# A change to a kernel

A Trainium2 kernel in raw Bass. Each change is traced through the code before it is run; then its result is given, and at the end why.

## The inputs

From the reference program:

~~~python
D_MODEL = 1024
BATCH = 1
SEQ = 256
DEPTH = 1
HEAD_DIM = 64
DIFF_WIDTH = D_MODEL // 2
DIFF_V_DIM = 2 * HEAD_DIM
N_DIFF_HEADS = DIFF_WIDTH // DIFF_V_DIM
MOBA_WIDTH = D_MODEL - DIFF_WIDTH
N_MOBA_HEADS = MOBA_WIDTH // HEAD_DIM
MIX_WIDTH = DIFF_WIDTH + MOBA_WIDTH
DQ_COLS = N_DIFF_HEADS * 2 * HEAD_DIM
DK_COLS = N_DIFF_HEADS * 2 * HEAD_DIM
DV_COLS = N_DIFF_HEADS * DIFF_V_DIM
MQ_COLS = N_MOBA_HEADS * HEAD_DIM
MK_COLS = N_MOBA_HEADS * HEAD_DIM
MV_COLS = N_MOBA_HEADS * HEAD_DIM
IN_WIDTH = DQ_COLS + DK_COLS + DV_COLS + MQ_COLS + MK_COLS + MV_COLS
Q_BLOCK = 128
MOBA_Q_BLOCK = 64
MOBA_BLOCK = 256
MOBA_TOPK = 3
N_BUCKETS = 32
MAX_DISTANCE = 128
N_BIAS_HEADS = N_DIFF_HEADS + N_MOBA_HEADS
N_GROUPS = 4
EXPERTS_PER_GROUP = 8
N_EXPERTS = N_GROUPS * EXPERTS_PER_GROUP
EXPERT_TOPK = 2
EXPERT_FF = D_MODEL // 2
EPS = 1e-6
NEG = -1e30
kernel_name = "hymba_diff_moba_hmoe_block"
_drawn_inputs = setup_inputs
def setup_inputs(seed: int = 0) -> dict:
    key = jax.random.key(seed)
    ks = jax.random.split(key, 24)
    f32 = jnp.float32
    nrm = lambda k, shape, s: jax.random.normal(k, shape, f32) * s
    gain = lambda k, shape: 1.0 + 0.05 * jax.random.normal(k, shape, f32)
    d = D_MODEL
    return {
        "x": nrm(ks[0], (BATCH, SEQ, d), 1.0),
        "c": nrm(ks[1], (BATCH, d), 1.0),
        "w_ada": nrm(ks[2], (DEPTH, d, 6 * d), 0.5 * d ** -0.5),
        "b_ada": nrm(ks[3], (DEPTH, 6 * d), 0.01),
        "pre_mix_gain": gain(ks[4], (DEPTH, d)),
        "post_mix_gain": gain(ks[5], (DEPTH, d)),
        "pre_ffn_gain": gain(ks[6], (DEPTH, d)),
        "post_ffn_gain": gain(ks[7], (DEPTH, d)),
        "w_in": nrm(ks[8], (DEPTH, d, IN_WIDTH), d ** -0.5),
        "lambda_q1": nrm(ks[9], (DEPTH, HEAD_DIM), 0.1),
        "lambda_k1": nrm(ks[10], (DEPTH, HEAD_DIM), 0.1),
        "lambda_q2": nrm(ks[11], (DEPTH, HEAD_DIM), 0.1),
        "lambda_k2": nrm(ks[12], (DEPTH, HEAD_DIM), 0.1),
        "diff_head_gain": gain(ks[13], (DEPTH, DIFF_V_DIM)),
        "w_out": nrm(ks[14], (DEPTH, MIX_WIDTH, d), MIX_WIDTH ** -0.5),
        "rel_bias": nrm(ks[15], (N_BUCKETS, N_BIAS_HEADS), 0.5),
        "w_group": nrm(ks[16], (DEPTH, d, N_GROUPS), d ** -0.5),
        "b_group": nrm(ks[17], (DEPTH, N_GROUPS), 0.01),
        "w_expert": nrm(ks[18], (DEPTH, d, N_EXPERTS), d ** -0.5),
        "b_expert": nrm(ks[19], (DEPTH, N_EXPERTS), 0.01),
        "w_gate": nrm(ks[20], (DEPTH, N_EXPERTS, d, EXPERT_FF), d ** -0.5),
        "w_up": nrm(ks[21], (DEPTH, N_EXPERTS, d, EXPERT_FF), d ** -0.5),
        "w_down": nrm(ks[22], (DEPTH, N_EXPERTS, EXPERT_FF, d), EXPERT_FF ** -0.5),
    }
def setup_inputs(seed=0):
    import zlib
    import numpy as np
    out = dict(_drawn_inputs(seed))
    spreads = {}
    factors = {'post_ffn_gain': 4.15,
     'lambda_q1': 8.0,
     'lambda_k1': 2.767,
     'b_group': 3.262,
     'b_expert': 2.959}
    for name, (base, spread) in spreads.items():
        noise = np.random.default_rng([zlib.crc32(name.encode()), seed]).standard_normal(out[name].shape)
        drawn = base * np.exp(spread * noise) if base else spread * noise
        out[name] = jnp.asarray(drawn.astype(out[name].dtype))
    for name, factor in factors.items():
        out[name] = (out[name] * factor).astype(out[name].dtype)
    return out
~~~

## The kernel

This version passes the check below. Parts that the changes do not touch are left out, as marked.

~~~python
import math
from contextlib import ExitStack
import concourse.bass as bass
from concourse import mybir
P = 128
SEQ, D = 256, 1024
TT = SEQ // P
DC = D // P
HEAD = 64
N_DIFF, N_MOBA = 4, 8
N_BIAS = N_DIFF + N_MOBA
PAIRS = N_DIFF + N_MOBA // 2
N_BUCKETS, MAX_DISTANCE = 32, 128
N_GROUPS, PER_GROUP = 4, 8
N_EXPERTS = N_GROUPS * PER_GROUP
# ... lines 16 to 22 left out
UPE = 6
SPLITS = 4
SLOTS = 64
PASSES = SEQ // SLOTS
# ... lines 27 to 33 stand in the diff
        n = 3 if b < 4 else 2
        units += ada2[:n]
        ada2 = ada2[n:]
    return units + [("wout", u, 0) for u in range(4)]
# ... lines 38 to 47 stand in the diff
    return n // RING + 1
def buckets():
    exact = N_BUCKETS // 2
# ... lines 51 to 62 left out
def build(nc, x, c, w_ada, b_ada, pre_mix_gain, post_mix_gain, pre_ffn_gain, post_ffn_gain, w_in,
# ... lines 64 to 68 left out
    with ctx:
        def sb(name, shape, dt=f32, at=ctx):
            return at.enter_context(nc.sbuf_tensor(name, shape, dt))
        def sem(name):
            return ctx.enter_context(nc.semaphore(name))
        W, WL = [], []
        for slot in range(RING):
            with nc.sbuf_tensor(f"W{slot}", [P, UW], f32) as w:
                W.append(w)
            WL.append(sb(f"WL{slot}", [P, UW], f32r))
        X = sb("X", [P, TT, D])
        with nc.sbuf_tensor("Hn", [P, TT, D], f32) as h:
            Hn = h
        HnL = sb("HnL", [P, UW], f32r)
        G2 = sb("G2", [P, D])
        ident = sb("ident", [P, P])
        ones = sb("ones", [P, P])
        ident16 = sb("ident16", [P, P], bf16)
        stack2 = sb("stack2", [P, SLOTS])
# ... lines 88 to 94 stand in the diff
        hgain = sb("hgain", [P, 1])
        wr = sb("wr", [P, DC, N_GROUPS + N_EXPERTS])
        brow = sb("brow", [1, N_GROUPS + N_EXPERTS])
# ... lines 98 to 105 left out
        early = ExitStack()
        toe = sb("toe", [P, N_BIAS, SEQ], at=early)
        S = sb("S", [P, 2, 2, 3 * P], at=early)
# ... lines 109 to 120 stand in the diff
        diag = MOD[:, D:2 * D].rearrange("p (n q) -> p n q", n=N_DIFF * TT)
        WH = sb("WH", [P, SPLITS, UW], f32r)
        H3 = sb("H3", [P, 3, TT, D], bf16)
        GU = sb("GU", [P, 2 * FF])
        XT = sb("XT", [P, DC, 2, SLOTS], f32r)
# ... lines 126 to 131 left out
        OG = sb("OG", [P, 2, TT, 2 * SLOTS])
        ST = sb("ST", [P, 2, SEQ], f32r)
        gcol = sb("gcol", [P, 2])
        junk = W[0][:, 0:D]
        PS = ctx.enter_context(nc.psum_tensor("PS", [P, 8, 512], f32))
        OUT = PS[:, 0:4, :].rearrange("p (t n) f -> p t (n f)", t=TT)
        ACC = PS[:, 4:8, :].rearrange("p (t n) f -> p t (n f)", t=TT)
# ... lines 139 to 150 stand in the diff
        score_mm, score_read, negmax, exp_ready, prob_ready = (sem(n) for n in ("score_mm", "score_read", "negmax", "exp_ready", "prob_ready"))
        pt_mm, pt_ready, pv_mm, y_ready = (sem(n) for n in ("pt_mm", "pt_ready", "pv_mm", "y_ready"))
        sq_mm, rms_ready, inv_rms, diag_ready, rms_mm, ydiff_ready = (
            sem(n) for n in ("sq_mm", "rms_ready", "inv_rms", "diag_ready", "rms_mm", "ydiff_ready"))
        out_mm, x2_ready, logit_mm, dve_step = (sem(n) for n in ("out_mm", "x2_ready", "logit_mm", "dve_step"))
        group_sub, group_exp, pair_sub, pair_exp = (sem(n) for n in ("group_sub", "group_exp", "pair_sub", "pair_exp"))
        routed, pos_mm, placed = (sem(n) for n in ("routed", "pos_mm", "placed"))
        hi_ready, lo_ready, split_used = sem("hi_ready"), sem("lo_ready"), sem("split_used")
        onehot_ready, prep_mm, gather_mm, scatT_ready, xt_ready = (
            sem(n) for n in ("onehot_ready", "prep_mm", "gather_mm", "scatT_ready", "xt_ready"))
        gu_read, gt_mm, silu_ready, hid_step, hid_ready = (
            sem(n) for n in ("gu_read", "gt_mm", "silu_ready", "hid_step", "hid_ready"))
        zero_ready, xh_ready, part_ready, rest_ready, h3_ready = (
            sem(n) for n in ("zero_ready", "xh_ready", "part_ready", "rest_ready", "h3_ready"))
        yh_ready, yl_ready, scat_mm = sem("yh_ready"), sem("yl_ready"), sem("scat_mm")
        cur_ready, pass_shift, final_row, stored = sem("cur_ready"), sem("pass_shift"), sem("final_row"), sem("stored")
# ... lines 167 to 177 stand in the diff
                pair(i)
            pair(LAST_PAIR)
        def all_passes(eng, one_pass):
            one_pass(0)
            most = eng.value_load(maxcnt[0:1, 0:1], min_val=0, max_val=SEQ)
# ... lines 183 to 213 left out
        def _(sp):
            def load(n, source):
                k = source.shape[1]
# ... lines 217 to 224 stand in the diff
                    sp.wait_ge(win_used, 2 * (a + 1))
                else:
                    sp.wait_ge(out_mm, TT)
            for n, (kind, a, b) in enumerate(UNITS):
                if n >= RING:
# ... lines 230 to 236 stand in the diff
                else:
                    load(n, w_out[0].rearrange("(h k p) n -> h p k n", h=4, p=P)[a])
            def stream(p):
                first = N_EXPERTS * p * UPE
# ... lines 241 to 267 left out
            for part in range(2 * TT):
                t, cols = part // 2, slice(part % 2 * 512, part % 2 * 512 + 512)
                sp.wait_ge(final_row, part + 1)
                sp.dma_start(out_v[:, t, cols], Hn[:, t, cols]).then_inc(stored, 16)
            sp.wait_ge(stored, 16 * 2 * TT)
        @block.gpsimd
        def _(pool):
            nc.gpsimd.memset(ones[:], 1.0).then_inc(pool_step, 1)
            nc.gpsimd.memset(epsb[:], EPS).then_inc(consts, 1)
# ... lines 277 to 284 stand in the diff
                           allow_small_or_imprecise_dtypes=True).then_inc(consts, 1)
            nc.gpsimd.iota(num32[:], pattern=[[0, TT], [1, N_EXPERTS]], base=-64, channel_multiplier=0,
                           allow_small_or_imprecise_dtypes=True).then_inc(consts, 1)
            nc.gpsimd.memset(MOD[:, 2 * D:], 0.0).then_inc(rest_zero, 1)
            nc.gpsimd.memset(line[:], NEG).then_inc(pool_step, 1)
            pool.wait_ge(pool_step, 2)
# ... lines 291 to 302 stand in the diff
            nc.gpsimd.tensor_tensor(stack2[:], ident[:, 0:SLOTS], ident[:, SLOTS:P], ALU.add).then_inc(consts, 1)
            pool.wait_ge(inv_rms, 1)
            n = N_DIFF * TT
            nc.gpsimd.tensor_tensor(diag, ident[:].rearrange("p (o q) -> p o q", o=1).to_broadcast([P, n, P]),
# ... lines 307 to 317 stand in the diff
            def prepare(e, buf, m, n):
                pool.wait_ge(cur_ready, m)
                if not isinstance(n, int) or n:
                    pool.wait_ge(onehot_ready, n * (2 * TT))
                column(e + 1, 1 - buf)
                for t in range(TT):
                    nc.gpsimd.tensor_scalar(OH[:, buf, t, :], slot_no[:], cur[:, buf, 0, t:t + 1], None,
                                            ALU.is_equal).then_inc(onehot_ready, 1)
# ... lines 326 to 328 left out
            def one_pass(p):
                at = (N_EXPERTS + 1) * p
# ... lines 331 to 339 left out
                with pool.Fori(1, N_EXPERTS // 2) as i:
                    for odd in (0, 1):
                        n = experts_before(i, odd, p)
                        pool.wait_ge(prep_mm, n - 1)
                        prepare(i * 2 + odd, odd, i * 2 + (odd + 1 + at), n)
            all_passes(pool, one_pass)
        @block.scalar
        def _(act):
# ... lines 348 to 363 stand in the diff
                nc.scalar.activation(st[:, n:n + 1], st[:, n:n + 1], ACT.Sqrt, bias=epsb[:], scale=1.0 / D).then_inc(stat_std, 1)
            act.wait_ge(x_in, 16)
# ... lines 366 to 382 stand in the diff
                bank = PS[:, projection_bank(b, h), :]
                if b in (2, 5):
# ... lines 385 to 391 stand in the diff
                for m in range(2):
                    for t, cols in ((0, slice(0, P)), (1, slice(P, 3 * P))):
                        col = 16 + 8 * (g % 2) + 2 * t + m
                        nc.scalar.activation(S[:, g % 2, m, cols], S[:, g % 2, m, cols], ACT.Exp,
                                             bias=st[:, col:col + 1],
                                             accum_out=st[:, col + 4:col + 5]).then_inc(exp_ready, 1)
# ... lines 398 to 409 left out
            with nc.allow_non_contiguous_dma(reason="small columns"):
# ... lines 411 to 414 left out
                act.dma_start(gain[:, 2, :], broadcast(pre_ffn_gain, D)).then_inc(gain_in, 16)
                act.dma_start(G2[:], broadcast(post_ffn_gain, D)).then_inc(gain_in, 16)
                act.dma_start(wr[:, :, 0:N_GROUPS], w_group[0].rearrange("(k p) n -> p k n", p=P)).then_inc(router_in, 16)
                act.dma_start(wr[:, :, N_GROUPS:], w_expert[0].rearrange("(k p) n -> p k n", p=P)).then_inc(router_in, 16)
                act.dma_start(brow[:, 0:N_GROUPS], b_group).then_inc(router_in, 16)
                act.dma_start(brow[:, N_GROUPS:], b_expert).then_inc(router_in, 16)
            projection(0)
# ... lines 422 to 429 stand in the diff
            nc.scalar.activation(st[:, 10:12], st[:, 8:10], ACT.Exp).then_inc(lam_exp, 1)
            exps(0)
            for j in range(6):
                projection(6 + j)
# ... lines 434 to 441 left out
            for g in range(N_DIFF, PAIRS):
# ... lines 443 to 447 left out
                if g == 4:
                    act.wait_ge(sq_mm, 1)
                    nc.scalar.activation(st[:, 56:64], PS[:, 7, 0:N_DIFF * TT], ACT.Sqrt, bias=epsb[:],
                                         scale=1.0 / (2 * HEAD)).then_inc(rms_ready, 1)
                part = g - 2
                act.wait_ge(mod_mm, part - 1)
                into = MOD[:, part * D:(part + 1) * D]
                if part == 4:
                    nc.scalar.activation(into, PS[:, 0:2, :].rearrange("p b f -> p (b f)"), ACT.Identity,
                                         bias=ones[:, 0:1]).then_inc(mod_row, 1)
                else:
                    nc.scalar.copy(into, PS[:, 0:2, :].rearrange("p b f -> p (b f)")).then_inc(mod_row, 1)
                outputs(g)
            nc.scalar.activation(st[:, 14:15], epsb[:], ACT.Sqrt).then_inc(warm, 1)
            act.wait_ge(pv_mm, PAIRS)
            act.wait_ge(gained, 3)
            for u in range(SPLITS):
                act.wait_ge(unit_in[ring_slot(0, u)], 16 * uses_of(BASE + u))
# ... lines 466 to 472 stand in the diff
                act.wait_ge(out_mm, t + 1)
                root_mean(2 + 2 * t, OUT[:, t, :], sq)
                if t:
                    h2_transposed(0)
                act.wait_ge(x2_ready, t + 1)
                root_mean(3 + 2 * t, X[:, t, :], sq)
# ... lines 479 to 490 left out
            def one_pass(p):
# ... lines 492 to 540 left out
                end = N_EXPERTS * (p + 1)
# ... lines 542 to 550 left out
        def _(dve):
            steps = [0]
            def link(ins):
                steps[0] += 1
                ins.then_inc(dve_step, 1)
                dve.wait_ge(dve_step, steps[0])
            def ada(n):
                _, a, k = ADA_ORDER[n]
                at = UNIT_AT[ADA_ORDER[n]]
                dve.wait_ge(unit_in[slot_of(at)], 16 * uses_of(at))
                if n:
                    dve.wait_ge(ada_used, n)
                m = MOD[:, a * UW:(a + 1) * UW]
# ... lines 564 to 592 stand in the diff
            nc.vector.tensor_reduce(st[:, 8:10], lams[:, 0:2, :], AX.X, ALU.add).then_inc(lam_sum, 1)
            dve.wait_ge(lam_exp, 1)
            link(nc.vector.tensor_tensor(st[:, 12:13], st[:, 11:12], st[:, 10:11], ALU.subtract))
# ... lines 596 to 610 stand in the diff
                    nc.vector.tensor_tensor(S[:, g % 2, :, cols], PS[:, 2:4, cols], bias, ALU.add).then_inc(score_read, 1)
                for t, cols in ((0, slice(0, P)), (1, slice(P, 3 * P))):
                    dve.wait_ge(score_read, 2 * g + 1 + t)
                    nc.vector.tensor_reduce(st[:, s0 + 2 * t:s0 + 2 * t + 2], S[:, g % 2, :, cols], AX.X, ALU.max,
                                            negate=True).then_inc(negmax, 1)
            def probabilities(g):
# ... lines 617 to 623 left out
                for t, cols in ((0, slice(0, P)), (1, slice(P, 3 * P))):
                    for m in range(2):
                        e = S[:, g % 2, m, cols]
                        r = st[:, inv + 2 * t + m:inv + 2 * t + m + 1]
                        if g < N_DIFF and m == 1:
                            r = st[:, 40 + t:41 + t]
                        ins = nc.vector.tensor_scalar(e, e, r, None, ALU.mult)
                        if g >= N_DIFF:
                            ins.then_inc(prob_ready, 1)
                        elif m == 1:
                            link(ins)
                    if g < N_DIFF:
# ... lines 636 to 651 stand in the diff
            nc.vector.reciprocal(st[:, 56:64], st[:, 56:64]).then_inc(inv_rms, 1)
            def scale_diff(half):
                dve.wait_ge(rms_mm, half + 1)
                yd = qkT[:, 2 * half:2 * half + 2, :].rearrange("p h t -> p (h t)")
                nc.vector.scalar_tensor_tensor(yd, yd, hgain[:], PS[:, 7, :], ALU.mult, ALU.mult).then_inc(ydiff_ready, 1)
# ... lines 657 to 666 left out
            for t in range(TT):
# ... lines 668 to 672 left out
                nc.vector.scalar_tensor_tensor(X[:, t, :], Hn[:, t, :], st[:, 48 + n:49 + n], X[:, t, :],
                                               ALU.mult, ALU.add).then_inc(x2_ready, 1)
                dve.wait_ge(x2_ready, t + 1)
                link(nc.vector.tensor_tensor(Hn[:, t, :], X[:, t, :], MOD[:, 4 * D:5 * D], ALU.mult))
                inverse(n + 1)
                dve.wait_ge(stat_inv, n + 2)
                nc.vector.scalar_tensor_tensor(Hn[:, t, :], Hn[:, t, :], st[:, 49 + n:50 + n], MOD[:, 3 * D:4 * D],
# ... lines 680 to 686 stand in the diff
            L = logits[:]
            G, E = L[:, :, 0:N_GROUPS], L[:, :, N_GROUPS:]
            g4 = lambda k: rt[:, k, :, 0:N_GROUPS]
            def spread(v, n):
                return v.rearrange("p (t o) -> p t o", o=1).to_broadcast([P, TT, n])
# ... lines 692 to 788 left out
            for t in range(TT):
# ... lines 790 to 792 left out
                dve.wait_ge(stat_inv, 7 + t)
                for half in range(2):
                    cols = slice(half * 512, half * 512 + 512)
                    nc.vector.scalar_tensor_tensor(Hn[:, t, cols], Hn[:, t, cols], st[:, 54 + t:55 + t], X[:, t, cols],
                                                   ALU.mult, ALU.add).then_inc(final_row, 1)
        @block.tensor
        def _(pe):
# ... lines 800 to 823 stand in the diff
                    for k in range(4):
# ... lines 825 to 841 stand in the diff
                if b >= 2:
                    pe.wait_ge(proj_ready, 2 * (b - (2 if b == 2 else 1)) + half + 1)
                w = [W[slot_of(UNIT_AT["win", b, k // 4])][:, (k % 4) * 512:(k % 4 + 1) * 512] for k in range(DC)]
                bank = projection_bank(b, half)
                if b in (2, 5):
                    for k in range(DC):
                        last = nc.tensor.matmul(PS[:, bank, :], hT[:, k, half * P:(half + 1) * P], w[k],
                                                start=(k == 0), stop=(k == DC - 1))
                else:
                    for s in range(2):
                        c0 = (2 * half + s) * P
                        for k in range(DC):
                            last = nc.tensor.matmul(PS[:, bank, s * SEQ:(s + 1) * SEQ], w[k][:, c0:c0 + P], hT[:, k, :],
                                                    start=(k == 0), stop=(k == DC - 1))
                last.then_inc(win_used, 1)
            def score(g):
# ... lines 858 to 864 left out
                for t in range(TT):
                    for m in range(2):
                        half = slice(64 * m, 64 * m + 64)
                        last = nc.tensor.matmul(PS[:, 2 + m, (0 if t == 0 else P):(P if t == 0 else 3 * P)],
# ... lines 869 to 871 left out
            def transpose_probabilities(g):
# ... lines 873 to 875 left out
                for m in range(1 if g < N_DIFF else 2):
                    for n in range(3):
                        last = nc.tensor.transpose(PS[:, 4 + m, n * P:(n + 1) * P], S[:, g % 2, m, n * P:(n + 1) * P], ident[:])
                last.then_inc(pt_mm, 1)
            def weigh_values(g):
# ... lines 881 to 887 left out
                bank = value_bank(g)
                if g < N_DIFF:
                    jobs = [(0, slice(0, P), Hn[:, 0, g * P:(g + 1) * P], Hn[:, 1, g * P:(g + 1) * P])]
                else:
                    jobs = []
                    for m in range(2):
                        c0 = 512 + (2 * (g - N_DIFF) + m) * HEAD
                        jobs.append((m, slice(64 * m, 64 * m + 64), Hn[:, 0, c0:c0 + HEAD], Hn[:, 1, c0:c0 + HEAD]))
                for m, rows, v0, v1 in jobs:
                    nc.tensor.matmul(PS[rows, bank, 0:SEQ], v0, PT[:, m, 0:SEQ], start=True, stop=False)
# ... lines 898 to 908 stand in the diff
                    pe.wait_ge(diag_ready, 1)
                else:
# ... lines 911 to 922 stand in the diff
            for j in range(6):
                projection(3 + j // 2, j % 2)
                if j < N_DIFF - 1:
# ... lines 926 to 935 left out
            for n in range(N_DIFF * TT):
                last = nc.tensor.matmul(PS[:, 7, n:n + 1], sq[:, n * P:(n + 1) * P], ones[:, 0:1], start=True, stop=True)
# ... lines 938 to 952 left out
            def project_out(t, rows, begin, end):
                for k in rows:
                    arrived(("wout", k // 2, 0))
                    for half in range(2):
                        wo = W[slot_of(UNIT_AT["wout", k // 2, 0])][:, (k % 2) * D + half * 512:(k % 2) * D + half * 512 + 512]
                        last = nc.tensor.matmul(PS[:, 2 * t + half, :], qkT[:, output_chunk(k), t * P:(t + 1) * P], wo,
                                                start=(begin and k == rows[0]), stop=(end and k == rows[-1]))
                if end:
                    last.then_inc(out_mm, 1)
            pe.wait_ge(ydiff_ready, 2)
# ... lines 963 to 969 stand in the diff
            project_out(1, [4, 5, 6, 7], False, True)
# ... lines 971 to 977 stand in the diff
                last = nc.tensor.matmul(lg, ones[0:1, :], brow[0:1, :], start=False, stop=True)
            last.then_inc(logit_mm, 1)
# ... lines 980 to 983 left out
            nc.tensor.matmul(PS[:, 1, E:2 * E], ones[:], m0, start=True, stop=False)
# ... lines 985 to 992 left out
            def one_pass(p):
                def gather(n, buf, turn):
# ... lines 995 to 997 left out
                    for k in range(DC):
                        for t in range(TT):
                            for part in range(3):
                                last = nc.tensor.matmul(PS[:, 2, k * SLOTS:(k + 1) * SLOTS], H3[:, part, t, k * P:(k + 1) * P],
# ... lines 1002 to 1004 left out
                def transpose_gate_up(n):
                    pe.wait_ge(gu_read, n + 1)
                    for q in range(2 * FC):
                        last = nc.tensor.matmul(PS[:, 0, q * SLOTS:(q + 1) * SLOTS], GU[:, q * P:(q + 1) * P], stack2[:],
                                                start=True, stop=True)
                    last.then_inc(gt_mm, 1)
                def prepare(n, buf):
# ... lines 1012 to 1014 left out
                    for t in range(TT):
                        last = nc.tensor.matmul(PS[:, 1, SEQ:SEQ + 1], OG[:, buf, t, :], ones[:, 0:1],
                                                start=(t == 0), stop=(t == TT - 1))
                    last.then_inc(prep_mm, 1)
                def scatter(n, buf):
                    for y, ready in ((YH, yh_ready), (YL, yl_ready)):
                        pe.wait_ge(ready, n + 1)
                        for t in range(TT):
                            for half in range(2):
                                last = nc.tensor.matmul(PS[:, 4 + 2 * t + half, :], ST[:, buf, t * P:(t + 1) * P],
# ... lines 1025 to 1093 left out
~~~

## The check

Each version is built for the chip and then run in the instruction-level simulator with its race detector on. The run must end, and the outputs must be finite and agree with the reference within bounds. A version can fail by a data race, a semaphore race, a deadlock, NaN or inf, wrong values, a read of memory that it has not written, or a refusal by the build. The simulator fills memory that was never written with NaN and refuses most reads of bytes that still belong to an earlier tile.

## Change 1, to the kernel above

~~~diff
--- before.py
+++ after.py
@@ -27,7 +27,7 @@
 LAST_PAIR = N_EXPERTS // 2 - 1
 SPARE = UPE + 3
 def prologue_units():
-    units = [("ada", 0, k) for k in range(DC)]
+    units = [("first", part, j) for part in (1, 0) for j in range(DC // 2)]
     ada2 = [("ada", a, k) for a in (1, 2) for k in range(DC)]
     for b in range(6):
         units += [("win", b, 0), ("win", b, 1)]
@@ -38,10 +38,7 @@
 UNITS = prologue_units()
 BASE = len(UNITS)
 UNIT_AT = {u: n for n, u in enumerate(UNITS)}
-def on_tensor(unit):
-    return unit[0] == "ada" and unit[1] == 0 and unit[2] % 2 == 1
-ADA_ORDER = [u for u in UNITS if u[0] == "ada" and not on_tensor(u)]
-FIRST_ADA = DC // 2
+ADA_ORDER = [u for u in UNITS if u[0] == "ada"]
 def slot_of(n):
     return n % RING
 def uses_of(n):
@@ -88,7 +85,9 @@
         before = sb("before", [P, P])
         slot_no = sb("slot_no", [P, 2 * SLOTS])
         num32 = sb("num32", [P, TT, N_EXPERTS])
-        cT = sb("cT", [P, DC])
+        gcols = sb("gcols", [P, DC])
+        scol = sb("scol", [P, DC])
+        shcol = sb("shcol", [P, DC])
         cS = sb("cS", [P, DC])
         st = sb("st", [P, 64])
         epsb = sb("epsb", [P, 1])
@@ -109,12 +108,11 @@
         PT = sb("PT", [P, 2, 3 * P], at=early)
         tabT = sb("tabT", [N_BIAS, N_BUCKETS], at=early)
         line = sb("line", [N_BIAS, 3 * P], at=early)
-        flip = sb("flip", [P, P], at=early)
         gain = sb("gain", [P, 3, D], at=early)
         qkT = sb("qkT", [P, 16, SEQ], at=early)
         hT = sb("hT", [P, DC, SEQ], at=early)
         MOD = sb("MOD", [P, 6 * D], at=early)
-        cSb = PT[:].rearrange("p m n -> p (m n)")[:, 256:768].rearrange("p (k m) -> p k m", m=P)
+        cR, gainR = PT[0:DC, 1, 0:P], PT[0:DC, 1, P:2 * P]
         lams = PT[:, 0, 0:4 * HEAD].rearrange("p (n d) -> p n d", n=4)
         early.close()
         sq = MOD[:, 0:D]
@@ -139,12 +137,15 @@
         line_dram = nc.dram_tensor("line_dram", [N_BIAS, 3 * P], f32).ap()
         unit_in = [sem(f"unit_in{s}") for s in range(RING)]
         spare_in = sem("spare_in")
-        ada_used, ada_mm, win_used, cs_ready = sem("ada_used"), sem("ada_mm"), sem("win_used"), sem("cs_ready")
+        ada_used, first_used, win_used = sem("ada_used"), sem("first_used"), sem("win_used")
+        c_mm, gain_mm, gcol_ready, scale_mm, scale_ready, shift_mm, shift_ready, hT_act, hT_dve = (
+            sem(n) for n in ("c_mm", "gain_mm", "gcol_ready", "scale_mm", "scale_ready", "shift_mm", "shift_ready", "hT_act", "hT_dve"))
+        xT_mm = sem("xT_mm")
         c_in, x_in, ada_b_in, ada_b_rest, pre_gain_in, gain_in, tab_in, lam_in = (
             sem(n) for n in ("c_in", "x_in", "ada_b_in", "ada_b_rest", "pre_gain_in", "gain_in", "tab_in", "lam_in"))
         router_in, hgain_in, line_out, toe_in = (sem(n) for n in ("router_in", "hgain_in", "line_out", "toe_in"))
         mod_zero, rest_zero, consts, table_set, pool_step = (sem(n) for n in ("mod_zero", "rest_zero", "consts", "table_set", "pool_step"))
-        c_silu, toe_mm, toe_ready, mod_mm, mod_row = (sem(n) for n in ("c_silu", "toe_mm", "toe_ready", "mod_mm", "mod_row"))
+        c_silu, mod_mm, mod_row = (sem(n) for n in ("c_silu", "mod_mm", "mod_row"))
         stat_sq, stat_std, stat_inv = sem("stat_sq"), sem("stat_std"), sem("stat_inv")
         h_ready, hT_mm, hT_ready = sem("h_ready"), sem("hT_mm"), sem("hT_ready")
         proj_ready, lam_sum, lam_exp, lam_ready = (sem(n) for n in ("proj_ready", "lam_sum", "lam_exp", "lam_ready"))
@@ -167,11 +168,17 @@
         gained, warm = sem("gained"), sem("warm")
         block = ctx.enter_context(nc.Block())
         def projection_bank(b, half):
-            return 2 * (b % 2) + half if b < 3 else half
+            return 4 + half if b == 1 else half
         def value_bank(g):
             return 6 + g % 2 if g < N_DIFF else 6
         def output_chunk(g):
             return g if g < N_DIFF else 4 + g
+        CHUNKS = 4
+        def first_done(part, j):
+            before_shift = DC
+            if part == 1:
+                return 2 * (j + 1)
+            return before_shift + 2 * (j + 1) + (CHUNKS - 1 if j == DC // 2 - 1 else 0)
         def by_pairs(eng, pair):
             pair(0)
             with eng.Fori(1, LAST_PAIR) as i:
@@ -217,8 +224,8 @@
                 sp.dma_start(W[slot_of(n)][:].rearrange("p (k f) -> p k f", k=k), source).then_inc(unit_in[slot_of(n)], 16)
             def wait_reader(n):
                 kind, a, b = UNITS[n]
-                if on_tensor(UNITS[n]):
-                    sp.wait_ge(ada_mm, b // 2 + 1)
+                if kind == "first":
+                    sp.wait_ge(first_used, first_done(a, b))
                 elif kind == "ada":
                     sp.wait_ge(ada_used, ADA_ORDER.index(UNITS[n]) + 1)
                 elif kind == "win":
@@ -230,7 +237,9 @@
                     wait_reader(n - RING)
                 elif n >= AHEAD:
                     sp.wait_ge(unit_in[n - AHEAD], 16)
-                if kind == "ada":
+                if kind == "first":
+                    load(n, w_ada[0].rearrange("(j two p) f -> j p two f", two=2, p=P)[b][:, :, a * D:(a + 1) * D])
+                elif kind == "ada":
                     load(n, w_ada[0, b * P:(b + 1) * P, a * UW:(a + 1) * UW].rearrange("p (k f) -> p k f", k=1))
                 elif kind == "win":
                     load(n, w_in[0].rearrange("(h k p) n -> h p k n", h=2, p=P)[b][:, :, a * 512:(a + 1) * 512])
@@ -277,8 +286,6 @@
             pool.wait_ge(pool_step, 1)
             nc.gpsimd.affine_select(out=ident[:], in_=ones[:], compare_op=ALU.is_equal, fill=0.0, base=0,
                                     pattern=[[-1, P]], channel_multiplier=1).then_inc(consts, 1)
-            nc.gpsimd.affine_select(out=flip[:], in_=ones[:], compare_op=ALU.is_equal, fill=0.0, base=1 - P,
-                                    pattern=[[1, P]], channel_multiplier=1).then_inc(consts, 1)
             nc.gpsimd.affine_select(out=before[:], in_=ones[:], compare_op=ALU.is_gt, fill=0.0, base=0,
                                     pattern=[[1, P]], channel_multiplier=-1).then_inc(consts, 1)
             nc.gpsimd.iota(slot_no[:], pattern=[[0, 2], [1, SLOTS]], base=0, channel_multiplier=0,
@@ -291,12 +298,12 @@
             pool.wait_ge(tab_in, 16)
             spread = buckets()
             for lo, hi, b in spread:
-                nc.gpsimd.tensor_scalar(line[:, 255 - hi:256 - lo], ones[0:N_BIAS, 0:1].to_broadcast([N_BIAS, hi - lo + 1]),
+                nc.gpsimd.tensor_scalar(line[:, P - 1 + lo:P + hi], ones[0:N_BIAS, 0:1].to_broadcast([N_BIAS, hi - lo + 1]),
                                         tabT[:, b:b + 1], None, ALU.mult).then_inc(table_set, 1)
             pool.wait_ge(table_set, len(spread))
             pool.dma_start(line_dram, line[:]).then_inc(line_out, 16)
             pool.wait_ge(line_out, 16)
-            pool.wait_ge(unit_in[DC - 2], 16)
+            pool.wait_ge(unit_in[slot_of(UNIT_AT["win", 0, 1])], 16)
             pool.dma_start(toe[:], bass.AP(line_dram.tensor, 0, [[1, P], [3 * P, N_BIAS], [1, SEQ]])).then_inc(toe_in, 16)
             pool.wait_ge(consts, 2)
             nc.gpsimd.tensor_copy(ident16[:], ident[:]).then_inc(consts, 1)
@@ -307,11 +314,11 @@
                                     st[:, 56:56 + n].rearrange("p (n o) -> p n o", o=1).to_broadcast([P, n, P]),
                                     ALU.mult).then_inc(diag_ready, 1)
             pool.wait_ge(gain_in, 48)
-            pool.wait_ge(mod_row, 2)
+            pool.wait_ge(mod_row, 1)
             nc.gpsimd.tensor_tensor(MOD[:, 2 * D:3 * D], MOD[:, 2 * D:3 * D], gain[:, 1, :], ALU.mult).then_inc(gained, 1)
+            pool.wait_ge(mod_row, 3)
+            nc.gpsimd.tensor_tensor(MOD[:, 4 * D:5 * D], MOD[:, 4 * D:5 * D], gain[:, 2, :], ALU.mult).then_inc(gained, 1)
             pool.wait_ge(mod_row, 4)
-            nc.gpsimd.tensor_tensor(MOD[:, 4 * D:5 * D], MOD[:, 4 * D:5 * D], gain[:, 2, :], ALU.mult).then_inc(gained, 1)
-            pool.wait_ge(mod_row, 5)
             nc.gpsimd.tensor_tensor(G2[:], G2[:], MOD[:, 5 * D:], ALU.mult).then_inc(gained, 1)
             def column(e, buf):
                 nc.gpsimd.tensor_copy(cur[:, buf, :, :], PG[:, bass.ds(e, 1), :, :].rearrange("p e a t -> p (e a) t")).then_inc(cur_ready, 1)
@@ -348,16 +355,18 @@
             def broadcast(row, n):
                 return bass.AP(row.tensor, row.offset, [[0, P], [1, n]])
             with nc.allow_non_contiguous_dma(reason="small columns"):
-                act.dma_start(cT[:], c.rearrange("b (k p) -> p (b k)", p=P)).then_inc(c_in, 16)
-                act.dma_start(tabT[:], rel_bias.rearrange("b h -> h b")).then_inc(tab_in, 16)
+                act.dma_start(cR, c.rearrange("b (k p) -> (b k) p", p=P)).then_inc(c_in, 16)
+                act.dma_start(gainR, pre_mix_gain.rearrange("b (k p) -> (b k) p", p=P)).then_inc(pre_gain_in, 16)
+                act.dma_start(X[:], x[0].rearrange("(t p) d -> p t d", p=P)).then_inc(x_in, 16)
                 act.wait_ge(mod_zero, 1)
                 act.dma_start(MOD[0:1, 0:2 * D], b_ada[:, 0:2 * D]).then_inc(ada_b_in, 16)
-                act.dma_start(X[:], x[0].rearrange("(t p) d -> p t d", p=P)).then_inc(x_in, 16)
-                act.dma_start(gain[:, 0, :], broadcast(pre_mix_gain, D)).then_inc(pre_gain_in, 16)
-                act.wait_ge(c_in, 16)
-                nc.scalar.activation(cS[:], cT[:], ACT.Silu).then_inc(c_silu, 1)
+                act.dma_start(tabT[:], rel_bias.rearrange("b h -> h b")).then_inc(tab_in, 16)
                 act.wait_ge(rest_zero, 1)
                 act.dma_start(MOD[0:1, 2 * D:], b_ada[:, 2 * D:]).then_inc(ada_b_rest, 16)
+                act.wait_ge(c_mm, 1)
+                nc.scalar.activation(cS[:], PS[:, 0, 0:DC], ACT.Silu).then_inc(c_silu, 1)
+                act.wait_ge(gain_mm, 1)
+                nc.scalar.copy(gcols[:], PS[:, 1, 0:DC]).then_inc(gcol_ready, 1)
             def root_mean(n, source, squares):
                 nc.scalar.activation(squares, source, ACT.Square, accum_out=st[:, n:n + 1]).then_inc(stat_sq, 1)
                 act.wait_ge(stat_sq, n + 1)
@@ -366,17 +375,18 @@
             act.wait_ge(consts, 1)
             for t in range(TT):
                 root_mean(t, X[:, t, :], Hn[:, t, :])
-            act.wait_ge(ada_mm, DC // 2)
-            nc.scalar.copy(MOD[:, 0:D], PS[:, 0:2, :].rearrange("p b f -> p (b f)")).then_inc(mod_row, 1)
-            def bias_matrix(b):
-                act.wait_ge(toe_mm, b + 1)
-                nc.scalar.copy(toe[:, 2 * b:2 * b + 2, :], PS[:, 4 + b % 4, :].rearrange("p (h j) -> p h j", h=2)).then_inc(toe_ready, 1)
-            for b in range(4):
-                bias_matrix(b)
-            for g in range(4):
-                act.wait_ge(hT_mm, g + 1)
-                nc.scalar.copy(hT[:, 4 * (g % 2):4 * (g % 2) + 4, (g // 2) * P:(g // 2 + 1) * P],
-                               PS[:, 4 + g, :].rearrange("p (k t) -> p k t", k=4)).then_inc(hT_ready, 1)
+            for t in range(TT):
+                act.wait_ge(stat_inv, t + 1)
+                nc.scalar.mul(Hn[:, t, :], X[:, t, :], st[:, 48 + t:49 + t]).then_inc(h_ready, 1)
+            act.wait_ge(xT_mm, 2 * TT)
+            act.wait_ge(scale_ready, 1)
+            for chunk in (0, 2):
+                act.wait_ge(shift_mm, chunk + 1)
+                nc.scalar.copy(shcol[:, 2 * chunk:2 * chunk + 2], PS[:, chunk, 0:2]).then_inc(shift_ready, 1)
+                act.wait_ge(shift_ready, chunk // 2 + 1)
+                for k in (2 * chunk, 2 * chunk + 1):
+                    nc.scalar.activation(hT[:, k, :], PS[:, 4 + chunk, (k % 2) * SEQ:(k % 2 + 1) * SEQ], ACT.Identity,
+                                         bias=shcol[:, k:k + 1], scale=scol[:, k:k + 1]).then_inc(hT_act, 1)
             def projection(half):
                 b, h = half // 2, half % 2
                 act.wait_ge(win_used, half + 1)
@@ -385,7 +395,8 @@
                     nc.scalar.copy(Hn[:, h, (b // 3) * 512:(b // 3) * 512 + 512], bank).then_inc(proj_ready, 1)
                 else:
                     chunk = {0: 0, 1: 4, 3: 8, 4: 12}[b] + 2 * h
-                    nc.scalar.mul(qkT[:, chunk:chunk + 2, :], bank.rearrange("p (s t) -> p s t", t=SEQ),
+                    bank = PS[:, 2 * h:2 * h + 2, 0:SEQ] if b == 0 else bank.rearrange("p (s t) -> p s t", t=SEQ)
+                    nc.scalar.mul(qkT[:, chunk:chunk + 2, :], bank,
                                   HEAD ** -0.5 if b in (0, 3) else 1.0).then_inc(proj_ready, 1)
             def exps(g):
                 act.wait_ge(negmax, 2 * (g + 1))
@@ -422,8 +433,6 @@
             projection(1)
             projection(2)
             projection(3)
-            for b in (4, 5):
-                bias_matrix(b)
             projection(4)
             projection(5)
             act.wait_ge(lam_sum, 1)
@@ -466,7 +475,7 @@
                 nc.scalar.copy(WH[:, u, :], W[ring_slot(0, u)][:]).then_inc(hi_ready, 1)
             def h2_transposed(t):
                 for g in (2 * t, 2 * t + 1):
-                    act.wait_ge(hT_mm, 4 + g + 1)
+                    act.wait_ge(hT_mm, g + 1)
                     nc.scalar.copy(hT[:, 4 * (g % 2):4 * (g % 2) + 4, t * P:(t + 1) * P],
                                    PS[:, 4 + g, :].rearrange("p (k t) -> p k t", k=4)).then_inc(hT_ready, 1)
             for t in range(TT):
@@ -564,29 +573,43 @@
                 nc.vector.scalar_tensor_tensor(m, W[slot_of(at)][:, :], cS[:, k:k + 1], m,
                                                ALU.mult, ALU.add).then_inc(ada_used, 1)
             nc.vector.memset(MOD[:, 0:2 * D], 0.0).then_inc(mod_zero, 1)
+            first_ops = [0]
+            def first(part, k, begin, end):
+                at = UNIT_AT["first", part, k // 2]
+                dve.wait_ge(unit_in[slot_of(at)], 16)
+                if first_ops[0]:
+                    dve.wait_ge(first_used, first_ops[0])
+                m = MOD[:, part * D + begin:part * D + end]
+                first_ops[0] += 1
+                nc.vector.scalar_tensor_tensor(m, W[slot_of(at)][:, (k % 2) * D + begin:(k % 2) * D + end], cS[:, k:k + 1], m,
+                                               ALU.mult, ALU.add).then_inc(first_used, 1)
             dve.wait_ge(c_silu, 1)
-            nc.vector.tensor_copy(cSb, cS[:].rearrange("p (k two) -> p k two", two=2)[:, :, 1:2].to_broadcast([P, DC // 2, P])).then_inc(cs_ready, 1)
             dve.wait_ge(ada_b_in, 16)
-            for n in range(FIRST_ADA):
-                ada(n)
+            for k in range(DC):
+                first(1, k, 0, D)
             def inverse(n):
                 dve.wait_ge(stat_std, n + 1)
                 nc.vector.reciprocal(st[:, 48 + n:49 + n], st[:, n:n + 1]).then_inc(stat_inv, 1)
-            def modulate(t, scale, shift, n):
-                dve.wait_ge(stat_inv, n + 1)
-                link(nc.vector.scalar_tensor_tensor(Hn[:, t, :], X[:, t, :], st[:, 48 + n:49 + n], scale, ALU.mult, ALU.mult))
-                nc.vector.tensor_tensor(Hn[:, t, :], Hn[:, t, :], shift, ALU.add).then_inc(h_ready, 1)
             inverse(0)
             inverse(1)
-            dve.wait_ge(pre_gain_in, 16)
-            dve.wait_ge(ada_mm, DC // 2)
-            link(nc.vector.scalar_tensor_tensor(MOD[:, D:2 * D], PS[:, 2:4, :].rearrange("p b f -> p (b f)"), 1.0, gain[:, 0, :],
-                                                ALU.add, ALU.mult))
-            dve.wait_ge(mod_row, 1)
-            for t in range(TT):
-                modulate(t, MOD[:, D:2 * D], MOD[:, 0:D], t)
+            first(0, 0, 0, D)
+            first(0, 1, 0, D)
+            dve.wait_ge(scale_mm, 1)
+            dve.wait_ge(gcol_ready, 1)
+            nc.vector.scalar_tensor_tensor(scol[:], PS[:, 2, 0:DC], 1.0, gcols[:], ALU.add, ALU.mult).then_inc(scale_ready, 1)
+            for k in range(2, DC - 1):
+                first(0, k, 0, D)
+            for chunk in range(CHUNKS):
+                first(0, DC - 1, chunk * (D // CHUNKS), (chunk + 1) * (D // CHUNKS))
+            dve.wait_ge(xT_mm, 2 * TT)
+            for chunk in (1, 3):
+                dve.wait_ge(shift_mm, chunk + 1)
+                link(nc.vector.tensor_copy(shcol[:, 2 * chunk:2 * chunk + 2], PS[:, chunk, 0:2]))
+                for k in (2 * chunk, 2 * chunk + 1):
+                    nc.vector.tensor_scalar(hT[:, k, :], PS[:, 4 + chunk, (k % 2) * SEQ:(k % 2 + 1) * SEQ],
+                                            scol[:, k:k + 1], shcol[:, k:k + 1], ALU.mult, ALU.add).then_inc(hT_dve, 1)
             dve.wait_ge(ada_b_rest, 16)
-            for n in range(FIRST_ADA, FIRST_ADA + 9):
+            for n in range(9):
                 ada(n)
             dve.wait_ge(lam_in, 64)
             link(nc.vector.tensor_tensor(lams[:, 0:2, :], lams[:, 0:2, :], lams[:, 2:4, :], ALU.mult))
@@ -596,15 +619,15 @@
             link(nc.vector.tensor_scalar(st[:, 13:14], st[:, 12:13], -LAMBDA_INIT, None, ALU.add))
             dve.wait_ge(hgain_in, 16)
             link(nc.vector.tensor_scalar(hgain[:], hgain[:], 1.0 - LAMBDA_INIT, None, ALU.mult))
-            dve.wait_ge(toe_ready, 6)
+            dve.wait_ge(toe_in, 16)
             def scores(g):
                 if g >= 2:
                     dve.wait_ge(pt_mm, g - 1)
                 dve.wait_ge(score_mm, g + 1)
                 s0 = 16 + 8 * (g % 2)
-                for t, cols, j in ((0, slice(0, P), slice(P, 2 * P)), (1, slice(P, 3 * P), slice(0, 2 * P))):
+                for t, cols, j in ((0, slice(0, P), slice(P - 1, None, -1)), (1, slice(P, 3 * P), slice(2 * P - 1, None, -1))):
                     if g < N_DIFF:
-                        bias = toe[:, g:g + 1, j].to_broadcast([P, 2, j.stop - j.start])
+                        bias = toe[:, g:g + 1, j].to_broadcast([P, 2, cols.stop - cols.start])
                     else:
                         h = N_DIFF + 2 * (g - N_DIFF)
                         bias = toe[:, h:h + 2, j]
@@ -636,16 +659,16 @@
                         nc.vector.tensor_tensor(S[:, g % 2, 0, cols], S[:, g % 2, 0, cols], S[:, g % 2, 1, cols],
                                                 ALU.add).then_inc(prob_ready, 2)
             scores(0)
-            ada(FIRST_ADA + 9)
+            ada(9)
             probabilities(0)
             for g in range(1, 5):
                 if g == 1:
-                    ada(FIRST_ADA + 10)
+                    ada(10)
                 scores(g)
-                ada(FIRST_ADA + 10 + g)
+                ada(10 + g)
                 probabilities(g)
             scores(5)
-            ada(FIRST_ADA + 15)
+            ada(15)
             scores(6)
             probabilities(5)
             dve.wait_ge(rms_ready, 1)
@@ -680,7 +703,7 @@
                                                ALU.mult, ALU.add).then_inc(h_ready, 1)
             nc.vector.memset(GU[:, 0:256], 0.0).then_inc(zero_ready, 1)
             for t in range(TT):
-                dve.wait_ge(hT_mm, 4 + 2 * (t + 1))
+                dve.wait_ge(hT_mm, 2 * (t + 1))
                 dve.wait_ge(part_ready, t + 1)
                 nc.vector.tensor_tensor(Hn[:, t, :], Hn[:, t, :], H3[:, 0, t, :], ALU.subtract).then_inc(rest_ready, 1)
             R = [rt[:, k, :, :] for k in range(10)]
@@ -800,24 +823,18 @@
             def arrived(unit):
                 at = UNIT_AT[unit]
                 pe.wait_ge(unit_in[slot_of(at)], 16 * uses_of(at))
-            pe.wait_ge(consts, 6)
+            pe.wait_ge(consts, 5)
             def sum_rows(parts, first_bank):
                 for b, part in enumerate(parts):
                     last = nc.tensor.matmul(PS[:, first_bank + b, :], ones[:], part, start=True, stop=True)
                 last.then_inc(mod_mm, 1)
             def mod_parts(a):
                 return [MOD[:, a * D + 512 * b:a * D + 512 * b + 512] for b in range(2)]
-            pe.wait_ge(cs_ready, 1)
-            for i in range(DC // 2):
-                if i == DC // 2 - 1:
-                    pe.wait_ge(ada_used, FIRST_ADA)
-                    for b, part in enumerate(mod_parts(0) + mod_parts(1)):
-                        nc.tensor.matmul(PS[:, b, :], ones[:], part, start=False, stop=False)
-                arrived(("ada", 0, 2 * i + 1))
-                for b in range(4):
-                    last = nc.tensor.matmul(PS[:, b, :], cSb[:, i, :], W[slot_of(UNIT_AT["ada", 0, 2 * i + 1])][:, b * 512:(b + 1) * 512],
-                                            start=(i == 0), stop=(i == DC // 2 - 1))
-                last.then_inc(ada_mm, 1)
+            def column(out, rows, gate):
+                pe.wait_ge(gate, 16)
+                return nc.tensor.matmul(out, rows, ident[0:DC, 0:DC], start=True, stop=True)
+            column(PS[:, 0, 0:DC], cR, c_in).then_inc(c_mm, 1)
+            column(PS[:, 1, 0:DC], gainR, pre_gain_in).then_inc(gain_mm, 1)
             def transpose_h(t, before_h, bank):
                 pe.wait_ge(h_ready, before_h + t + 1)
                 for half in range(2):
@@ -825,17 +842,41 @@
                         last = nc.tensor.transpose(PS[:, bank + 2 * t + half, k * P:(k + 1) * P],
                                                    Hn[:, t, (4 * half + k) * P:(4 * half + k + 1) * P], ident[:])
                     last.then_inc(hT_mm, 1)
-            def flip_bias(b):
-                if b == 0:
-                    pe.wait_ge(toe_in, 16)
-                nc.tensor.matmul(PS[:, 4 + b % 4, :], flip[:], toe[:, 2 * b:2 * b + 2, :].rearrange("p h j -> p (h j)"),
-                                 start=True, stop=True).then_inc(toe_mm, 1)
-            for b in range(4):
-                flip_bias(b)
+            def add_rows(out, part, k):
+                return nc.tensor.matmul(out, MOD[:, part * D + k * P:part * D + (k + 1) * P], ones[:, 0:1], start=True, stop=True)
+            pe.wait_ge(first_used, DC)
+            pe.wait_ge(gcol_ready, 1)
+            for k in range(DC):
+                last = add_rows(PS[:, 2, k:k + 1], 1, k)
+            last.then_inc(scale_mm, 1)
             for t in range(TT):
-                pe.wait_ge(toe_ready, 2 * (t + 1))
-                transpose_h(t, 0, 4)
-            pe.wait_ge(hT_ready, 4)
+                pe.wait_ge(h_ready, t + 1)
+                for half in range(2):
+                    for k in range(4 * half, 4 * half + 4):
+                        last = nc.tensor.transpose(PS[:, 4 + k // 2, (k % 2) * SEQ + t * P:(k % 2) * SEQ + (t + 1) * P],
+                                                   Hn[:, t, k * P:(k + 1) * P], ident[:])
+                    last.then_inc(xT_mm, 1)
+            pe.wait_ge(scale_ready, 1)
+            for chunk in range(CHUNKS):
+                pe.wait_ge(first_used, first_done(0, DC // 2 - 1) - (CHUNKS - 1 - chunk))
+                for j in range(2):
+                    last = add_rows(PS[:, chunk, j:j + 1], 0, 2 * chunk + j)
+                last.then_inc(shift_mm, 1)
+            def first_projection():
+                for upper in range(2):
+                    arrived(("win", 0, upper))
+                    w = W[slot_of(UNIT_AT["win", 0, upper])]
+                    for s in range(2 * TT):
+                        if s >= 2 and not upper:
+                            pe.wait_ge(hT_dve if s % 2 else hT_act, 4)
+                        for k in range(4 * upper, 4 * upper + 4):
+                            if s == 0 and k % 2 == 0:
+                                pe.wait_ge(hT_dve if k % 4 else hT_act, 2 * (k // 4) + 2)
+                            c0 = (k % 4) * 512 + s * P
+                            last = nc.tensor.matmul(PS[:, s, 0:SEQ], w[:, c0:c0 + P], hT[:, k, :],
+                                                    start=(k == 0), stop=(k == DC - 1))
+                        if upper and s % 2:
+                            last.then_inc(win_used, 1)
             def projection(b, half):
                 arrived(("win", b, 0))
                 arrived(("win", b, 1))
@@ -898,11 +939,11 @@
                     last = nc.tensor.matmul(PS[rows, bank, P:SEQ], v1, PT[:, m, SEQ:3 * P], start=False, stop=True)
                 last.then_inc(pv_mm, 1)
             def sum_part(a):
-                pe.wait_ge(ada_used, FIRST_ADA + DC * (a // 2))
+                pe.wait_ge(ada_used, DC * (a // 2))
                 if a == 2:
                     pe.wait_ge(proj_ready, 12)
                 else:
-                    pe.wait_ge(mod_row, a - 1)
+                    pe.wait_ge(mod_row, a - 2)
                 sum_rows(mod_parts(a), 0)
             def spread_inverse(half):
                 if half == 0:
@@ -911,12 +952,9 @@
                     pe.wait_ge(ydiff_ready, half)
                 nc.tensor.matmul(PS[:, 7, :], ones[:], diag[:, 4 * half:4 * half + 4, :].rearrange("p n q -> p (n q)"),
                                  start=True, stop=True).then_inc(rms_mm, 1)
-            projection(0, 0)
-            projection(0, 1)
+            first_projection()
             projection(1, 0)
             projection(1, 1)
-            for b in (4, 5):
-                flip_bias(b)
             projection(2, 0)
             projection(2, 1)
             score(0)
@@ -963,7 +1001,7 @@
             pe.wait_ge(score_read, 2 * PAIRS)
             project_out(1, [0, 1, 2, 3], True, False)
             weigh_values(7)
-            pe.wait_ge(mod_row, 5)
+            pe.wait_ge(mod_row, 4)
             project_out(0, [0, 1, 2, 3], True, False)
             pe.wait_ge(y_ready, N_DIFF + PAIRS)
             project_out(0, [4, 5, 6, 7], False, True)
@@ -971,7 +1009,7 @@
             pe.wait_ge(router_in, 64)
             for t in range(TT):
                 transpose_h(t, 2, 4)
-                pe.wait_ge(hT_ready, 4 + 2 * (t + 1))
+                pe.wait_ge(hT_ready, 2 * (t + 1))
                 lg = PS[:, 0, t * 36:(t + 1) * 36]
                 for k in range(DC):
                     nc.tensor.matmul(lg, hT[:, k, t * P:(t + 1) * P], wr[:, k, :], start=(k == 0), stop=False)
~~~

### Trace

1. Inventory, in diff order.
 - `prologue_units`: eight "first" units (part 1 then part 0, j 0..3) replace the eight "ada",0 units.
 - `ADA_ORDER` holds 16 units; `FIRST_ADA` and `on_tensor` go.
 - New SBUF: `gcols`, `scol`, `shcol`; `cT` and `flip` go; `cR`, `gainR` lie in `PT` row 1.
 - Semaphores: about seven more.
 - `projection_bank`: b=1 moves to banks 4, 5; `first_done` is new.
 - SP: waits and loads for "first".
 - Pool: one `consts` increment less, `line` reversed, the toe gate moved, `mod_row` counts down by one.
 - ACT: DMA order, silu and gain from PSUM, x scaled on ACT, half of `hT`; `bias_matrix` gone.
 - DVE: `first`, `scol`, other half of `hT`, reversed toe slices.
 - PE: `column`, `add_rows`, x transposes, `first_projection`; renumbered waits.

2. Loads. `(j two p) f -> j p two f` at [b], columns a*D..(a+1)*D, is [128, 2, 1024], and `load` views W as k=2 by 1024: 2048 columns, equal to UW. `first` reads `(k % 2) * D + begin`, which is the right k block. It waits for a flat 16, not `uses_of`. Would units 0..7 ever be a slot's second use? Only if RING were below 8. The RING line is left out; the old `unit_in[DC - 2]` shows at least 7, and `SPARE = UPE + 3`, which is 9, suggests a larger ring. Left there.

3. `first_used` by hand. Part 1: k=0..7 gives 1..8. Part 0: k=0..6 gives 9..15, then four chunks give 16..19. `first_done(1,0)`=2, `first_done(1,3)`=8, `first_done(0,0)`=10, `first_done(0,2)`=14, `first_done(0,3)`=8+8+3=19. Each equals the last reader of its unit. Every accumulation waits for the previous count, so the read-modify-write on MOD is ordered.

4. `consts`. Increments now: epsb, ident, before, slot_no, num32, making 5; then ident16 and stack2. `pe.wait_ge(consts, 5)` is met by exactly the first five, since ident16 follows them. A wait for 8 in left-out code would hang, as the total falls from 8 to 7; no printed line has one.

5. Start-up cycle? ACT issues cR, gainR and X, waits `mod_zero` (DVE's first instruction) and `rest_zero` (Pool, before its `tab_in` wait), then `c_mm`. PE needs only `consts` 5 and `c_in`. DVE waits `c_silu` and `ada_b_in`, both fed by ACT without DVE's help. No cycle. `column`: lhsT [8,128], rhs ident[0:8,0:8], output [128,8]: legal, and K sits on partitions 0..7 on both sides. `cR` and `gainR` take flat columns 384..639 of PT, `lams` 0..255: disjoint.

6. Banks 0..3 before the projection. Bank 0: c column, read by ACT before `c_silu`. Bank 1: gain column, read before `gcol_ready`. Bank 2: scale columns, written after `gcol_ready`, read by DVE up to `scale_ready`. The shift matmuls follow `pe.wait_ge(scale_ready, 1)`, so banks 0, 1, 2 have no live reader; bank 3 is new. Chunk c waits 16+c and sums MOD columns 256c..256c+255, just finished. Each `start=True` clears a bank's bits but not its data, as the Trainium skill's PSUM page says, and no group here accumulates, so neighbouring columns survive.

7. x path. ACT squares into Hn, DVE `inverse` raises `stat_inv`, ACT scales X into Hn and raises `h_ready` 1, 2. `xT_mm` counts 2 halves by 2 tiles, so 4. Column placement (k%2)*256+t*128 in bank 4+k//2 matches the readers. ACT reads banks 4 and 6, DVE 5 and 7, after all four transposing increments; no engine shares a bank. Does DVE read `scol` without a link? It waits `shift_mm`, which PE raises after waiting `scale_ready`: ordered. `shcol` is linked on DVE and guarded by `shift_ready` 1, 2 on ACT. Both pointer scalars are fp32.

8. `first_projection`. `hT_act`: k 0, 1, 4, 5; `hT_dve`: 2, 3, 6, 7. At upper=0, s=0: k=0 waits act 2, k=2 waits dve 2. s=1 writes bank 1, whose shift columns DVE copied before dve 2. s=2 waits act 4 (bank 2 copied), s=3 dve 4 (bank 3 copied). At upper=1, k=4 asks act 4 and k=6 asks dve 4. One open group per bank, so a group's `start` clears no other's bits. `win_used` rises at s=1 and s=3; ACT half 0 then reads banks 0, 1 while PE writes 2, 3. Shape [128,2,256] on both sides of the mul.

9. Later banks. b=1 writes 4 and 5: their readers ended at act 4 and dve 4. b=2 half 0 waits `proj_ready` 1 (banks 0, 1 read), half 1 waits 2, which also frees banks 2 and 3 for `score(0)`. Bank 4's next writer, `transpose_probabilities`, depends on probabilities that need the b=1 keys, although its wait lines are left out.

10. Toe without the flip. line[127+d] holds bias(d); toe[p,h,j]=line[p+j]. At t=0, j=127-c gives d=p-c; at t=1, j=255-c gives d=128+p-c. Both match the causal distances; d<0 falls on the NEG fill; the top index 382 is within 384. The counts 128 and 256 agree with `cols.stop - cols.start`. Is a step of -1 legal? The Trainium skill's advanced-details page lists unit step +1 or -1 for a VectorE mode, so the engine takes one; that the slicing accepts `None` as stop with a step of -1 is not shown. DVE now waits `toe_in` 16 itself.

11. Renumbering. `mod_row` goes up for parts 2..5 as 1..4: Pool waits 1, 3, 4; `sum_part(3)` waits 1; project_out waits 4. `mod_mm` is unchanged. `hT_mm` and `hT_ready` start from 0, so g+1 and 2(t+1) fit. `h_ready` is 2 from ACT, then DVE's 3, 4. `ada` runs 0..8, 9, 10, 11..14, 15: sixteen.

12. Removing `flip` moves gain, qkT, hT and MOD down 512 bytes under the later buffers. WH ends at 32768, now inside gain (23168..35456), and ACT waits `gained` 3 and `pv_mm` before writing it. XT covers slightly more of hT, long after its readers in routing. Lines 126 to 131 are not printed, so those edges stay open.

13. Weighing. No printed fault was found. The riskiest new access is PE's write of banks 1..3 while shift columns are being copied, closed by `pe.wait_ge(hT_dve if s % 2 else hT_act, 4)` and the s=0 waits. What remains is reversed slicing in the builder, a left-out `consts` wait and the shifted overlay. The forecast is a pass.

Verdict before the run: it passes the check (chance of passing: 85 in 100).

### Result

The version passed the check. It also gave the right result on a Trainium2 chip.

## Why change 1 passed

A near version failed with a data race:

~~~text
PsumBankConflict: PSUM bank conflict (core 0): PE WRITE(PS) and the earlier Activation READ(PS) both use PSUM bank 2, partitions 0-31, and nothing orders them: the earlier instruction is Activation instruction #18 and engine PE is only synchronized with Activation instructions through #17.
Prior Instruction I-982 : ACT TensorCopy wait:S[shift_mm]>=3 out=[dt.float32@shcol_set+4:[[8, 128], [1, 2]]] in=[dt.float32@PS_set+1024:[[4096, 128], [1, 2]]]  update:S[shift_ready]++1
[cut]
~~~

From that version to this one:

~~~diff
--- before.py
+++ after.py
@@ -868,4 +868,6 @@
                     w = W[slot_of(UNIT_AT["win", 0, upper])]
                     for s in range(2 * TT):
+                        if s >= 2 and not upper:
+                            pe.wait_ge(hT_dve if s % 2 else hT_act, 4)
                         for k in range(4 * upper, 4 * upper + 4):
                             if s == 0 and k % 2 == 0:
~~~

The easiest place to break is the reuse of PSUM banks 0 to 3. `add_rows` puts the shift columns there, ACT copies banks 0 and 2, DVE copies banks 1 and 3, and `first_projection` then writes bank `s`.

At `s == 0` with `upper` 0 the waits in `k` order are `hT_act` 2 and `hT_dve` 2, then the s loop moves on. They cover the copies of banks 0 and 1 only. Banks 2 and 3 are covered by `pe.wait_ge(hT_dve if s % 2 else hT_act, 4)` at `s >= 2` with `upper` 0: count 4 follows the chunk 2 copy on ACT and the chunk 3 copy on DVE.

The near version lacks those two lines. Its message names PE's write and ACT's read `wait:S[shift_mm]>=3`, at element 1024, which is bank 2. ACT's order is copy, k=0, k=1, then this copy, #18; `hT_act` 2 is raised by k=1, hence "only synchronized with Activation instructions through #17". Bank 3 against DVE was likely exposed too; the message does not name it.

The rule is the message's: two engines in one bank and quadrant need an order. The PSUM page states the same, with `PSUM_COLLISION` on the chip; no chip run of the near version is shown. This version passed on the chip by its own run.

The trace in hindsight. Step 8 decided it: "s=2 waits act 4 (bank 2 copied), s=3 dve 4 (bank 3 copied)". That is the near version's missing order, and step 13 names the same line.

Two steps are false. Step 5 says that `c_silu` and `ada_b_in` are "both fed by ACT without DVE's help", but ACT waits `mod_zero`, which DVE raises, before it feeds either; that memset stands before DVE's own waits, so there is still no cycle. Step 9 says: "their readers ended at act 4 and dve 4". Bank 4 holds chunk 0 and bank 5 chunk 1, so their readers end at `hT_act` 2 and `hT_dve` 2; PE had waited for 4 anyway, so the closure stands.

Steps 2 (RING), 4 (an unseen `consts` wait), 9 (bank 4's next writer) and 12 (the overlay's edges) rested on left-out lines, step 10 on unshown builder slicing. The pass settles these doubts for this build.

To carry over. When small results are parked in PSUM banks that a later matmul loop reuses, check for each bank that the matmul waits on a count raised after that bank's last reader; a count that covers the first banks' readers need not cover the rest.
